# A change to a kernel

A Trainium2 kernel in raw Bass. Each change is traced through the code before it is run; then its result is given, and at the end why.

## The inputs

From the reference program:

~~~python
D_MODEL = 1024
BATCH = 1
SEQ = 256
DEPTH = 2
N_BRANCH = 4
A_HEADS = 4
A_HEAD_DIM = 128
A_WIDTH = A_HEADS * A_HEAD_DIM
IDX_HEADS = 4
IDX_DIM = 64
TOPK_MAX = 256
CB_WIDTH = 512
CB_CONV = 31
CC_WIDTH = 512
CC_CONV = 3
SB_HEADS = 4
SB_HEAD_DIM = 128
SB_WIDTH = SB_HEADS * SB_HEAD_DIM
D_FF = 2816
FFN_CONV = 3
ROPE_THETA = 500000.0
ROT_FRACTION_DIV = 4
BLOCK_Q = 128
NORM_EPS = 1e-6
SPLIT_SIZES = (A_WIDTH, A_WIDTH, A_WIDTH, IDX_HEADS * IDX_DIM, IDX_DIM, IDX_HEADS,
               2 * CB_WIDTH, 3 * CC_WIDTH, 3 * SB_WIDTH, N_BRANCH * D_MODEL)
N_IN = sum(SPLIT_SIZES)
RMS_EPS = 1e-6
Q_BLOCK = 128
MLA_HEADS = 4
MLA_NOPE = 64
MLA_ROPE = 32
MLA_V = 64
MLA_Q_LORA = 256
MLA_KV_LORA = 128
MLA_WIDTH = MLA_HEADS * MLA_V
ROPE_THETA_2 = 10000.0
GDN_HEADS = 4
GDN_DK = 128
GDN_DV = 128
GDN_CONV = 4
GDN_CHUNK = 64
GDN_WIDTH = GDN_HEADS * GDN_DV
MOBA_HEADS = 4
MOBA_DH = 64
MOBA_BLOCK = 256
MOBA_TOPK = 3
MOBA_WIDTH = MOBA_HEADS * MOBA_DH
T5_BUCKETS = 32
def setup_inputs(seed=0):
    out = dict(first_inputs(seed))
    for name, value in second_inputs(seed + 1).items():
        if name != "x":
            out[name + "_2"] = value
    return out
def setup_inputs(seed=0):
    import zlib
    import numpy as np
    out = dict(_drawn_inputs(seed))
    spreads = {}
    factors = {'g_qa': 6.894,
     'g_ka': 6.419,
     'cb_ln_b': 5.441,
     'norm_w_2': 8.0,
     'mla_q_norm_2': 8.0,
     'mla_w_uq_2': 2.901,
     'mla_kv_norm_2': 8.0,
     'gdn_norm_w_2': 8.0,
     't5_table_2': 4.911,
     'final_norm_w_2': 2.782}
    for name, (base, spread) in spreads.items():
        noise = np.random.default_rng([zlib.crc32(name.encode()), seed]).standard_normal(out[name].shape)
        drawn = base * np.exp(spread * noise) if base else spread * noise
        out[name] = __import__('jax').numpy.asarray(drawn.astype(out[name].dtype))
    for name, factor in factors.items():
        out[name] = (out[name] * factor).astype(out[name].dtype)
    return out
~~~

## The kernel

This version passes the check below. Parts that the changes do not touch are left out, as marked.

~~~python
from contextlib import ExitStack
import numpy as np
import concourse.bass as bass
from concourse import mybir
F32 = mybir.dt.float32
F32R = mybir.dt.float32r
I32 = mybir.dt.int32
ALU = mybir.AluOpType
ACT = mybir.ActivationFunctionType
AX = mybir.AxisListType
P = 128
S = 256
D = 1024
L = 2
# ... lines 15 to 17 left out
PART = 2 * 512
NPART = 4
# ... lines 20 to 49 left out
def mix0(l):
    return l * (MIX_PARTS + FFN_PARTS)
def ffn0(l):
    return mix0(l) + MIX_PARTS
def two0(l):
    return mix0(L) + l * TWO_PARTS
# ... lines 56 to 75 left out
def by_place(plan):
    out = {}
    for task, places in plan.items():
        for step, place in enumerate(places):
# ... lines 80 to 85 stand in the diff
    def run(self, steps):
        for task, step in steps:
            g, due = self.programs.get(task, (None, None))
# ... lines 89 to 94 left out
        self.sems, self.table, self.bank, self.left = sems, {}, {}, {}
        self.first = True
# ... lines 97 to 99 left out
    def up(self, name):
        self.count[name] += 1
        return self.sems[name], 1
    def now(self, name):
        return self.sems[name], self.count[name]
    def put(self, name, *key):
        self.table[key] = self.now(name)
    def at(self, *key):
        return self.table.get(key, (None, 0)) if self.first else self.table[key]
# ... lines 109 to 114 left out
SEMS = ("hi.a", "lo.v", "first.p", "second.p", "init.v",
        "norm.a", "norm.v", "norm.g", "norm.p", "mix.a", "mix.v", "ffn.a", "ffn.v", "two.a", "two.v",
        "tables.v", "tables.a", "tables.p", "conv.p", "conv.a", "conv.v", "conv.g",
        "indexer.p", "indexer.a", "indexer.v", "indexer.g", "sparse.p", "sparse.a", "sparse.v", "sparse.g",
# ... lines 119 to 125 stand in the diff
        def sb(name, shape, dt=F32):
            return ctx.enter_context(nc.sbuf_tensor(name, shape, dt))
        def sem(name):
            return ctx.enter_context(nc.semaphore("s_" + name.replace(".", "_")))
        banks = [ctx.enter_context(nc.psum_tensor(f"bank{i}", [P, 512], F32)) for i in range(8)]
        ring = sb("ring", [P, NSLOT, SLOT])
        whi = sb("whi", [P, NPART, PART], F32R)
        wlo = sb("wlo", [P, NPART, PART], F32R)
# ... lines 134 to 136 left out
        hhi = sb("hhi", [P, 8, S], F32R)
        hlo = sb("hlo", [P, 8, S], F32R)
# ... lines 139 to 143 left out
        xn = sb("xn", [P, 2, D])
        st = sb("st", [P, 512])
        sgb = sb("sgb", [P, 4, S])
        tab = sb("tab", [32, 4])
        ptb = sb("ptb", [P, 3, 4, 128])
        pt = [[ptb[:, 0], None], [ptb[:, 1], ptb[:, 2]]]
        first = ExitStack()
        fhi = first.enter_context(nc.sbuf_tensor("fhi", [P, 2, 4, S], F32R))
        flo = first.enter_context(nc.sbuf_tensor("flo", [P, 2, 4, S], F32R))
        w1 = first.enter_context(nc.sbuf_tensor("w1", [P, 18568], F32))
        first.close()
        second = ExitStack()
        second.enter_context(nc.sbuf_tensor("below", [P, 13312], F32))
# ... lines 157 to 174 left out
        def cols(h):
            return slice(h * P, h * P + P)
# ... lines 177 to 189 left out
        toepS = part1(13320, 512)[0:4]
        rt = blocks(part1(14344, 192))
        gains = part1(15368, 640)
# ... lines 193 to 198 stand in the diff
        fy, fsg = A1.rearrange("p (c s) -> p c s", c=4), B1.rearrange("p (c s) -> p c s", c=4)
        F = [(fhi[:, q], flo[:, q]) for q in range(2)]
        big = part2(0, 8192)
# ... lines 202 to 223 left out
        qc, kc, vc = (c4(big[:, o * S:(o + 4) * S]) for o in (8, 12, 16))
# ... lines 225 to 253 left out
        SEM = {n: sem(n) for n in SEMS}
        DMA = {n: sem("dma_" + n) for n in DMAS}
        s_slot = [sem(f"slot{i}") for i in range(NSLOT)]
        V = Values(SEM)
        up, now, put, at = V.up, V.now, V.put, V.at
# ... lines 259 to 261 left out
        def prm(name, layer, a0=0, a1=None):
            o, n = PL[name]
            o += layer * NPL
            return par[:, o + a0:o + (n if a1 is None else a1)]
# ... lines 266 to 272 left out
        ident = con("ident")
# ... lines 274 to 320 left out
        def part_raw(j):
            i, k0, k1, c0, c1 = parts[j]
            _, k, n = loads[i]
            return ring[:, i % NSLOT, 0:k * n].rearrange("p (k n) -> p k n", k=k)[:, k0:k1, c0:c1]
        def part_of(buf, j):
            _, k0, k1, c0, c1 = parts[j]
            return buf[:, j % NPART, 0:(k1 - k0) * (c1 - c0)].rearrange("p (k n) -> p k n", k=k1 - k0)
# ... lines 328 to 330 left out
            def take(self, e, kind, *key):
                b = self.turn[kind] % 4 + (4 if kind == "s" else 0)
                self.turn[kind] += 1
                for left in V.left.get(self.held[b], {}).values():
                    e.wait_ge(*left)
                self.held[b], V.bank[key] = key, b
                return banks[b]
        def bank(*key):
            return banks[V.bank.get(key, 0)]
        def leave(name, *key):
            V.left.setdefault(key, {})[name] = now(name)
        def tensor(e):
            ps = Banks()
            def group(o, pairs, start=True, stop=True):
                for i, (l_, r_) in enumerate(pairs):
                    done = e.matmul(o, l_, r_, start=start and i == 0, stop=stop and i == len(pairs) - 1)
                return done
            def turn(o, i_):
                n = i_.shape[0]
# ... lines 350 to 364 stand in the diff
                if mid:
                    mid()
                low_ready(j)
                for u in range(n):
                    o = held[u // 2][:, (u % 2) * S:(u % 2) * S + S]
                    for k in range(kn):
                        done = e.matmul(o, wl[:, k, cols(u)], sh[:, k0 + k, :], start=False, stop=closes,
                                        skip_group_check=True)
                done.then_inc(*up("second.p"))
            def toks(j, held, n, src, k0, opens, closes, mid=None):
                wh, wl = part_of(whi, j), part_of(wlo, j)
                sh, sl = src
                kn = wh.shape[1]
                e.wait_ge(SEM["hi.a"], j + 1)
                for u in range(2):
                    for k in range(kn):
                        for s_ in (sh, sl):
                            done = e.matmul(held[u][:, 0:n], s_[:, k0 + k, cols(u)], wh[:, k, 0:n], stop=False,
                                            start=opens and k == 0 and s_ is sh, skip_group_check=True)
                done.then_inc(*up("first.p"))
                if mid:
                    mid()
                low_ready(j)
                for u in range(2):
                    for k in range(kn):
# ... lines 390 to 406 stand in the diff
                    bk = ps.take(e, "s", tag, "lg", l, tb, hp)
                    for j in range(2):
                        h = hp + 2 * j if rowtiles else 2 * hp + j
                        done = group(bk[:, j * nk:(j + 1) * nk], [(qT(h, tb), kT(h, 0, nk))])
# ... lines 411 to 538 left out
            hh = (hhi, hlo)
            def mix_p(l):
# ... lines 541 to 544 left out
                def between(j):
                    return lambda: side.run(MIX_AT.get(2 * (j - mix0(l)), ()))
                def behind(j):
                    side.run(MIX_AT.get(2 * (j - mix0(l)) + 1, ()))
                for name, kind, n, _ in MIX_IN:
# ... lines 550 to 557 stand in the diff
                for key, _, name, q in BRANCHES:
                    for hf in range(2):
                        held = [ps.take(e, "m", name, "gate", l, hf, i) for i in range(2)]
                        for i in range(4):
                            chans(j, held, 4, hh, 2 * i, i == 0, i == 3, between(j))
# ... lines 563 to 565 left out
                        held = [ps.take(e, "m", name, l, hf, i) for i in range(2)]
                        if key == "ya":
                            e.wait_ge(*at(key, l, 0))
                            e.wait_ge(*at(key, l, 1))
                        else:
                            e.wait_ge(*at(key, l))
                        for i in range(2):
                            chans(j, held, 4, F[q], 2 * i, i == 0, i == 1, between(j))
                            behind(j)
# ... lines 575 to 586 stand in the diff
                def down(j, i6, n):
# ... lines 588 to 594 stand in the diff
                j = ffn0(l)
                for i6 in range(6):
                    n = 4 if i6 < 5 else 2
# ... lines 598 to 611 stand in the diff
                    bk = ps.take(e, "s", "bias", h)
                    e.wait_ge(DMA["bi"], 64)
                    e.wait_ge(DMA["fl"], 16)
                    group(bk[:, 0:S], [(bufB[:, 0:128], bufA[:, h * S:(h + 1) * S])]).then_inc(*up("bias.p"))
# ... lines 616 to 735 left out
            def delta_p(l):
# ... lines 737 to 795 left out
                for c in range(4):
# ... lines 797 to 814 left out
                    if c:
                        for h in range(4):
                            e.matmul(bko[:, h * 64:h * 64 + 64], Sst[h], qg[:, h, tc], start=h == 0, stop=False,
                                     skip_group_check=True)
# ... lines 819 to 827 left out
                    for h in range(4):
                        done = e.matmul(bko[:, h * 64:h * 64 + 64], Ut[rows, tb, cols(h)],
                                        AT[rows, tb, h * P + 64 * hf:h * P + 64 * hf + 64], start=c == 0, stop=True,
                                        skip_group_check=True)
# ... lines 832 to 851 left out
            def two_p(l):
# ... lines 853 to 856 left out
                def between(j):
                    return lambda: side.run(TWO_AT.get(2 * (j - two0(l)), ()))
                def behind(j):
                    side.run(TWO_AT.get(2 * (j - two0(l)) + 1, ()))
                for name, _, _ in TWO_IN:
                    if name == "ba":
                        bk = ps.take(e, "m", name, l)
                        wh, wl = part_of(whi, j), part_of(wlo, j)
# ... lines 865 to 873 left out
                        done.then_inc(*up("second.p"))
                        j += 1
                    elif name == "cvg":
                        heldv = [ps.take(e, "m", "cv", l, i) for i in range(2)]
                        heldg = ps.take(e, "m", "cg", l)
                        for i in range(4):
                            values_and_gate(j, heldv, heldg, 2 * i, i == 0, i == 3, between(j))
                            behind(j)
                            j += 1
# ... lines 883 to 894 stand in the diff
                acc = {}
# ... lines 896 to 908 stand in the diff
                for half_ in range(2):
                    w_ = (wh, wl)[half_]
                    for u in range(4):
                        for k in range(2):
                            for s_ in ((hhi, hlo) if half_ == 0 else (hhi,)):
# ... lines 914 to 930 left out
        def scalar(e):
            cut = [0]
            def split_hi(j):
# ... lines 934 to 938 left out
                if j >= NPART:
                    e.wait_ge(SEM["first.p"], j - NPART + 1)
                    e.wait_ge(*at("lo", j - NPART))
                e.activation(part_of(whi, j), part_raw(j), ACT.Copy).then_inc(*up("hi.a"))
            def split_to(j):
                while cut[0] <= j:
# ... lines 945 to 973 stand in the diff
                for h in range(4):
                    e.activation(g[:, h], g[:, h], ACT.Exp, bias=st[:, s0 + h:s0 + h + 1],
                                 accum_out=st[:, s0 + 4 + h:s0 + 5 + h]).then_inc(*up(name))
                put(name, tag, "exp", l, tb)
            def probsT_a(name, l, tag, war):
                for tb in range(2):
# ... lines 980 to 983 left out
                    e.activation(pt[tb][0].rearrange("p h k -> p (h k)"), bk[:, :], ACT.Copy).then_inc(*up(name))
# ... lines 985 to 1013 left out
            def indexer_a(l):
                yield 0
                for tb in range(2):
                    e.wait_ge(*at("ibuf", l, tb))
                    e.activation(mk[:, tb, 0:64], ibuf[:, tb, 256:320], ACT.Square,
                                 accum_out=st[:, 16 + 2 * tb:17 + 2 * tb]).then_inc(*up("indexer.a"))
# ... lines 1020 to 1057 left out
            def stick_a(l):
# ... lines 1059 to 1081 left out
                for g in range(2):
# ... lines 1083 to 1085 left out
                    e.activation(F[0][0][:, 2 * g:2 * g + 2], two(bk[:, :]), ACT.Copy).then_inc(*up("stick.a"))
                    put("stick.a", "yd", "hi", l, g)
            def short_a(l):
                yield 3
                e.wait_ge(*at("cgate", l))
# ... lines 1091 to 1097 stand in the diff
                def copies(name, dst_of, scale=None):
                    for i in range(2):
                        bk = bank(name, l, i)
# ... lines 1101 to 1104 left out
                        e.activation(dst, bk[:, 0:dst.shape[1]], ACT.Copy, **kw).then_inc(*up("mix.a"))
# ... lines 1106 to 1149 left out
                for n_b, (key, bi, name, _) in enumerate(BRANCHES):
                    for hf in range(2):
# ... lines 1152 to 1170 left out
                        if n_b == 3 and hf == 1:
                            for q in range(2):
                                if q == 0:
                                    e.wait_ge(*at(name, "gate", l, hf))
                                e.wait_ge(*at("merged", l, 3, q))
                                e.activation(hhi[:, 2 * q:2 * q + 2], mer1[:, 2 * q:2 * q + 2], ACT.Copy).then_inc(*up("mix.a"))
                                put("mix.a", "mhi", l, q)
                        for i in range(2):
                            side.run(MIX_AT.get(2 * (j - mix0(l)), ()))
                            split_to(j + 4)
                            side.run(MIX_AT.get(2 * (j - mix0(l)) + 1, ()))
                            j += 1
                for q in range(2, 4):
# ... lines 1184 to 1190 stand in the diff
                j = ffn0(l)
                for i6 in range(6):
                    n = 4 if i6 < 5 else 2
                    for i in range(4):
                        split_to(j + 4)
                        j += 1
                    for i in range(n // 2):
                        bk = bank("gate", l, i6, i)
                        if i == 0:
                            e.wait_ge(*at("gate", l, i6))
                        e.wait_ge(*(at("gtaps", l, i6 - 1, i) if i6 else at("gpad", l)))
                        e.activation(gpad[:, i, :, 2:258], two(bk[:, :]), ACT.Copy).then_inc(*up("ffn.a"))
# ... lines 1203 to 1207 left out
                    e.wait_ge(*at("gtaps", l, i6, n // 2 - 1))
                    e.activation(fsg[:, 0:n], fy[:, 0:n], ACT.Sigmoid).then_inc(*up("ffn.a"))
                    put("ffn.a", "fsig", l, i6)
                    for i in range(n // 2):
                        e.wait_ge(*at("fy", l, i6, i))
                        if i6 > 1:
                            e.wait_ge(*at("down", l, i6 - 2, 1))
                        e.activation(F[i6 % 2][0][:, 2 * i:2 * i + 2], fy[:, 2 * i:2 * i + 2], ACT.Copy).then_inc(*up("ffn.a"))
                        put("ffn.a", "f", "hi", l, i6, i)
# ... lines 1217 to 1225 stand in the diff
                    for p_ in range(2):
                        e.wait_ge(*at("taps", l, tag, p_))
                        if i and p_ == 0:
                            e.wait_ge(*at(("kc", "qc")[i - 1], l))
                        e.activation(flat(sgb[:, 2 * p_:2 * p_ + 2]), flat((kc, qc, vc)[i][:, 2 * p_:2 * p_ + 2]),
# ... lines 1231 to 1260 left out
            def latent_a(l):
                yield 0
                for tb in range(2):
                    s0 = 16 + 8 * tb
                    e.wait_ge(*at("m0", "in", l, tb))
                    e.activation(mtmp[:, tb, 0:256], m0[:, tb, 0:256], ACT.Square,
                                 accum_out=st[:, s0:s0 + 1]).then_inc(*up("latent.a"))
                    e.activation(bufC[:, 512 + 128 * tb:640 + 128 * tb], m0[:, tb, 256:384], ACT.Square,
                                 accum_out=st[:, s0 + 1:s0 + 2]).then_inc(*up("latent.a"))
# ... lines 1270 to 1273 left out
                for c in range(2):
                    e.activation(cqT[:, c], bk[:, c * S:c * S + S], ACT.Copy,
                                 scale=prm("qn2", l, c, c + 1)).then_inc(*up("latent.a"))
# ... lines 1277 to 1372 left out
            def two_a(l):
                for k, name in enumerate(("mla_w_uq_2", "mla_w_ukv_2")):
                    src = a[name][l].rearrange("(k p) n -> p k n", p=P) if k == 0 else a[name][l]
# ... lines 1376 to 1388 left out
                for n, (name, _, _) in enumerate(TWO_IN):
# ... lines 1390 to 1418 left out
                    elif name == "cqk":
                        for i, dst in enumerate((cq, ck)):
                            if i == 0:
                                e.wait_ge(*at(name, "done", l))
                            e.activation(flat(dst), bank(name, l, i)[:, :], ACT.Copy,
                                         scale=(0.125, 1.0)[i]).then_inc(*up("two.a"))
                            leave("two.a", name, l, i)
                        put("two.a", "cqk", "in", l)
                    elif name == "cvg":
                        for tb in range(2):
                            if tb == 0:
                                e.wait_ge(*at(name, "done", l))
                            e.activation(cv[:, tb], bank("cv", l, tb)[:, 0:256], ACT.Copy).then_inc(*up("two.a"))
# ... lines 1432 to 1438 left out
                if l == L - 1:
                    e.wait_ge(*at("mla", "out", "in", l, 1))
                    e.dma_start(bufA, a["final_w"]).then_inc(DMA["fn"], 16)
                e.wait_ge(*at("z", "done", l))
# ... lines 1443 to 1449 stand in the diff
                    j += 1
            e.dma_start(posi[:, :], a["pos"]).then_inc(DMA["pos"], 16)
            e.dma_start(tab[:, :], a["t5_table_2"]).then_inc(DMA["tab"], 16)
# ... lines 1453 to 1465 stand in the diff
                c = slice(512 * nh, 512 * nh + 512)
                e.wait_ge(*at("y", 0, nh))
                e.dma_start(out[0, 0:P, c], xn[:, 0, c]).then_inc(DMA["out"], 16)
        def vector(e):
            def split_lo(j):
                if j >= len(parts):
                    return
                e.wait_ge(SEM["hi.a"], j + 1)
                if j >= NPART:
                    e.wait_ge(SEM["second.p"], j - NPART + 1)
                e.tensor_tensor(part_of(wlo, j), part_raw(j), part_of(whi, j), ALU.subtract).then_inc(*up("lo.v"))
                put("lo.v", "lo", j)
            cut = [0]
            def split_to(j):
# ... lines 1480 to 1507 stand in the diff
                e.tensor_tensor(tmp[:, 0], x1, c, ALU.mult).then_inc(*up(name))
                e.tensor_tensor(tmp[:, 1], x2, s_, ALU.mult).then_inc(*up(name))
                e.tensor_tensor(tmp[:, 2], x2, c, ALU.mult).then_inc(*up(name))
                e.tensor_tensor(tmp[:, 3], x1, s_, ALU.mult).then_inc(*up(name))
                e.wait_ge(*now(name))
                e.tensor_tensor(x1, tmp[:, 0], tmp[:, 1], ALU.subtract).then_inc(*up(name))
# ... lines 1514 to 1541 left out
            def tables_v(l):
# ... lines 1543 to 1570 left out
                for which in range(2):
                    yield 1 + 2 * which
                    src = ang
# ... lines 1574 to 1775 left out
            def short_v(l):
# ... lines 1777 to 1793 left out
                e.tensor_tensor(yc, yc, gbS, ALU.mult).then_inc(*up(name))
                put(name, "cgate", l)
# ... lines 1796 to 1811 stand in the diff
                for name, _, _, _ in MIX_IN:
                    for i in range(4):
                        side.run(MIX_AT.get(2 * (j - mix0(l)), ()))
                        split_to(j + 4)
                        side.run(MIX_AT.get(2 * (j - mix0(l)) + 1, ()))
# ... lines 1817 to 1835 left out
                def low_v(q):
                    e.wait_ge(*at("mhi", l, q))
                    e.tensor_tensor(hlo[:, 2 * q:2 * q + 2], mer1[:, 2 * q:2 * q + 2], hhi[:, 2 * q:2 * q + 2],
                                    ALU.subtract).then_inc(*up("mix.v"))
                    put("mix.v", "mlo", l, q)
                for n_b, (key, bi, name, _) in enumerate(BRANCHES):
                    for hf in range(2):
# ... lines 1843 to 1855 left out
                        for i in range(2):
# ... lines 1857 to 1870 left out
                                e.tensor_tensor(m2, m2, g2, ALU.add).then_inc(*up("mix.v"))
                                put("mix.v", "merged", l, n_b, q)
# ... lines 1873 to 1884 stand in the diff
                put("ffn.v", "gpad", l)
                for i6 in range(6):
                    n = 4 if i6 < 5 else 2
                    for i in range(4):
                        split_to(j + 4)
                        j += 1
                    for i in range(n // 2):
                        last = [None] * 2
                        e.wait_ge(*at("gpad", l, i6, i))
# ... lines 1894 to 1911 left out
                    e.wait_ge(*at("up", l, i6))
                    e.wait_ge(*now("ffn.v"))
                    for i in range(n // 2):
                        y2 = fy[:, 2 * i:2 * i + 2]
                        e.tensor_tensor(y2, y2, two(bank("up", l, i6, i)[:, :]), ALU.mult).then_inc(*up("ffn.v"))
                        leave("ffn.v", "up", l, i6, i)
                        put("ffn.v", "fy", l, i6, i)
                        e.wait_ge(*at("f", "hi", l, i6, i))
                        e.tensor_tensor(F[i6 % 2][1][:, 2 * i:2 * i + 2], y2, F[i6 % 2][0][:, 2 * i:2 * i + 2],
                                        ALU.subtract).then_inc(*up("ffn.v"))
                        put("ffn.v", "f", l, i6, i)
# ... lines 1923 to 1932 stand in the diff
                    e.wait_ge(*at("bias", h))
                    e.tensor_copy(bia[:, h, :], bank("bias", h)[:, 0:S]).then_inc(*up("bias.v"))
# ... lines 1935 to 2190 left out
            def outs_v(l):
                for step, c in enumerate(OUT_ORDER):
                    yield step
                    y2 = yT[:, 2 * c:2 * c + 2]
                    if c in (1, 2):
                        hi, lo = hhi[:, 2 * c:2 * c + 2], hlo[:, 2 * c:2 * c + 2]
# ... lines 2197 to 2205 left out
            def two_v(l):
# ... lines 2207 to 2223 left out
                        four_taps(l, ("kc", "qc", "vc").index(name), 0)
# ... lines 2225 to 2229 left out
                        put("two.v", "mgs", l)
                for i in range(2):
                    if i == 0:
# ... lines 2233 to 2262 stand in the diff
                    put("norm.v", "y", tb, nh)
        def gpsimd(e):
# ... lines 2265 to 2273 stand in the diff
                root("conv.g", st[:, 14:16], st[:, 12:14], 2)
                put("conv.g", "crs", l)
            def indexer_g(l):
# ... lines 2277 to 2328 left out
            e.wait_ge(SEM["init.v"], 2)
# ... lines 2330 to 2336 left out
            norm_g("out", 0)
        def sync(e):
            def issue(i):
# ... lines 2340 to 2346 stand in the diff
            issue(1)
            issue(2)
            e.dma_start(cst[:, 128:NCN], a["consts"][:, 128:NCN]).then_inc(DMA["c"], 16)
# ... lines 2350 to 2353 left out
            for nh in range(2):
                c = slice(512 * nh, 512 * nh + 512)
                e.wait_ge(*at("y", 1, nh))
                e.dma_start(out[0, P:2 * P, c], xn[:, 1, c]).then_inc(DMA["out"], 16)
# ... lines 2358 to 2361 left out
        V.first = False
# ... lines 2363 to 2381 left out
    def put(name, m):
        o, w = CN[name]
        c[0:m.shape[0], o:o + w] = m
# ... lines 2385 to 2415 left out
    return c, oh, np.ascontiguousarray(np.eye(P, dtype=np.float32)[::-1])
def pack_params(a):
    cols = []
# ... lines 2419 to 2460 left out
~~~

## The check

Each version is built for the chip and then run in the instruction-level simulator with its race detector on. The run must end, and the outputs must be finite and agree with the reference within bounds. A version can fail by a data race, a semaphore race, a deadlock, NaN or inf, wrong values, a read of memory that it has not written, or a refusal by the build. The simulator fills memory that was never written with NaN and refuses most reads of bytes that still belong to an earlier tile.

## Change 1, to the kernel above

~~~diff
--- before.py
+++ after.py
@@ -80,6 +80,7 @@
             out.setdefault(place, []).append((task, step))
     return out
 MIX_AT, TWO_AT = by_place(MIX_PLAN), by_place(TWO_PLAN)
+NORM_STEPS = ((0, 0), (0, 1), (1, 0), (1, 1), (0, 2), (1, 2), (0, 3), (1, 3))
 class Tasks:
     def __init__(self, **programs):
         self.programs = {n: (g, next(g, None)) for n, g in programs.items()}
@@ -119,7 +120,7 @@
         "stick.p", "stick.a", "stick.v", "short.a", "short.v", "bias.p", "bias.v", "taps.a", "taps.v",
         "decay.p", "decay.a", "decay.v", "latent.p", "latent.a", "latent.v", "latent.g",
         "outs.a", "outs.v", "others.p", "others.a", "others.v", "others.g", "delta.p", "delta.a", "delta.v", "delta.g")
-DMAS = ("x", "id", "c", "p", "pos", "tab", "gn", "sc", "bi", "fl", "u", "fn", "out")
+DMAS = ("x0", "x1", "id", "c", "p", "pos", "tab", "gn", "sc", "bi", "fl", "u", "fn", "out")
 def build(nc, a, out):
     ctx = ExitStack()
     with ctx:
@@ -193,6 +194,7 @@
         mer1 = c4(part1(16008, 2048))
         qk = [heads(A1, 8), heads(B1, 8)]
         vA = blocks(vAf)
+        diag = xn[:, :, 0:P]
         xnf = xn[:, :, :].rearrange("p t n -> p (t n)")
         qkT = c4(xnf)
         wk, rl = mer1[:, 4:6, :], mer1[:, 0:4, :]
@@ -350,15 +352,19 @@
                 return e.transpose(o, i_, ident[0:n, 0:n])
             def low_ready(j):
                 e.wait_ge(*at("lo", j))
-            def chans(j, held, n, src, k0, opens, closes, mid=None):
+            def chans(j, held, n, src, k0, opens, closes, mid=None, normed=None):
                 wh, wl = part_of(whi, j), part_of(wlo, j)
                 sh, sl = src
                 kn = wh.shape[1]
                 e.wait_ge(SEM["hi.a"], j + 1)
-                for u in range(n):
-                    o = held[u // 2][:, (u % 2) * S:(u % 2) * S + S]
-                    for k in range(kn):
-                        for s_ in (sh, sl):
+                if normed:
+                    e.wait_ge(*at("hhi", *normed, 1, k0 // 2))
+                for s_ in (sh, sl):
+                    if normed and s_ is sl:
+                        e.wait_ge(*at("hlo", *normed, 1, k0 // 2))
+                    for u in range(n):
+                        o = held[u // 2][:, (u % 2) * S:(u % 2) * S + S]
+                        for k in range(kn):
                             done = e.matmul(o, wh[:, k, cols(u)], s_[:, k0 + k, :], stop=False, skip_group_check=True,
                                             start=opens and k == 0 and s_ is sh and u % 2 == 0)
                 done.then_inc(*up("first.p"))
@@ -390,17 +396,41 @@
                         done = e.matmul(held[u][:, 0:n], sh[:, k0 + k, cols(u)], wl[:, k, 0:n], start=False, stop=closes,
                                         skip_group_check=True)
                 done.then_inc(*up("second.p"))
+            def last_pair(j, acc, src, k0, tag, l):
+                sh, sl = src
+                for tb in range(2):
+                    for nh in range(2):
+                        wh, wl = part_of(whi, j + nh), part_of(wlo, j + nh)
+                        if tb == 0:
+                            e.wait_ge(SEM["hi.a"], j + nh + 1)
+                        for k in range(2):
+                            for s_ in (sh, sl):
+                                done = e.matmul(acc[nh][tb][:, :], s_[:, k0 + k, cols(tb)], wh[:, k, :], start=False,
+                                                stop=False, skip_group_check=True)
+                        if tb == 0:
+                            low_ready(j + nh)
+                        else:
+                            done.then_inc(*up("first.p"))
+                        for k in range(2):
+                            done = e.matmul(acc[nh][tb][:, :], sh[:, k0 + k, cols(tb)], wl[:, k, :], start=False, stop=True,
+                                            skip_group_check=True)
+                        if tb == 0:
+                            done.then_inc(*up("norm.p"))
+                            put("norm.p", "acc", tag, l, tb, nh)
+                        else:
+                            done.then_inc(*up("second.p"))
+                            put("second.p", "acc", tag, l, tb, nh)
             def norm_p(name, l):
-                e.wait_ge(DMA["id"], 16)
-                for c in range(0, 8, 2):
-                    bk = ps.take(e, "m", "nT", name, l, c)
-                    for j in range(2):
-                        for tb in range(2):
-                            if j == 0:
-                                e.wait_ge(*at("xn", name, l, tb, c // 4))
-                            done = turn(bk[:, j * S + tb * P:j * S + tb * P + P], xn[:, tb, cols(c + j)])
-                    done.then_inc(*up("norm.p"))
-                    put("norm.p", "nT", name, l, c)
+                for tb in range(2):
+                    for g in range(2):
+                        bk = ps.take(e, "s" if (name, l) == ("two", 1) else "m", "nT", name, l, tb, g)
+                        if g == 0:
+                            e.wait_ge(*at("diag", name, l, tb))
+                        for i in range(4):
+                            c = 4 * (i // 2) + 2 * g + i % 2
+                            done = group(bk[:, cols(i)], [(x[:, tb, cols(c)], diag[:, tb])])
+                        done.then_inc(*up("norm.p"))
+                        put("norm.p", "nT", name, l, tb, g)
             def logits_p(name, l, tb, tag, qT, kT, rowtiles=False):
                 nk = P * (tb + 1)
                 for hp in range(2):
@@ -550,8 +580,9 @@
                     held = [ps.take(e, "m", name, l, i) for i in range(2)]
                     for i in range(4):
                         if name == "glu_b":
-                            e.wait_ge(*at("h", "mix", l, i))
-                        (chans if kind == "chans" else toks)(j, held, n, hh, 2 * i, i == 0, i == 3, between(j))
+                            chans(j, held, n, hh, 2 * i, i == 0, i == 3, between(j), ("mix", l))
+                        else:
+                            (chans if kind == "chans" else toks)(j, held, n, hh, 2 * i, i == 0, i == 3, between(j))
                         behind(j)
                         j += 1
                     put("second.p", name, l)
@@ -575,12 +606,13 @@
                             j += 1
                         put("second.p", name, l, hf)
                 acc = [ps.take(e, "s", "merge", l, i) for i in range(4)]
-                for c in range(4):
+                for c in range(3):
                     e.wait_ge(*at("mlo", l, c))
                     for nh in range(2):
-                        toks(j, [acc[nh], acc[2 + nh]], 512, hh, 2 * c, c == 0, c == 3)
+                        toks(j, [acc[nh], acc[2 + nh]], 512, hh, 2 * c, c == 0, False)
                         j += 1
-                        put("second.p", "merge", l, nh)
+                e.wait_ge(*at("mlo", l, 3))
+                last_pair(j, [[acc[nh], acc[2 + nh]] for nh in range(2)], hh, 6, "mix", l)
             def ffn_p(l):
                 norm_p("ffn", l)
                 acc = [ps.take(e, "s", "down", l, i) for i in range(4)]
@@ -588,7 +620,7 @@
                     for k in range(0, n, 2):
                         e.wait_ge(*at("f", l, i6, k // 2))
                         for nh in range(2):
-                            toks(j, [acc[nh], acc[2 + nh]], 512, F[i6 % 2], k, i6 == 0 and k == 0, i6 == 5)
+                            toks(j, [acc[nh], acc[2 + nh]], 512, F[i6 % 2], k, i6 == 0 and k == 0, False)
                             j += 1
                             put("second.p", "down", l, i6, nh)
                     return j
@@ -598,14 +630,14 @@
                     for name in ("gate", "up"):
                         held = [ps.take(e, "m", name, l, i6, i) for i in range((n + 1) // 2)]
                         for i in range(4):
-                            if i6 == 0 and name == "gate":
-                                e.wait_ge(*at("h", "ffn", l, i))
-                            chans(j, held, n, hh, 2 * i, i == 0, i == 3)
+                            chans(j, held, n, hh, 2 * i, i == 0, i == 3,
+                                  normed=("ffn", l) if i6 == 0 and name == "gate" else None)
                             j += 1
                         put("second.p", name, l, i6)
                     if i6:
                         j = down(j, i6 - 1, 4)
-                down(j, 5, 2)
+                e.wait_ge(*at("f", l, 5, 0))
+                last_pair(j, [[acc[nh], acc[2 + nh]] for nh in range(2)], F[1], 0, "ffn", l)
             def bias_p(l):
                 for h in range(4):
                     yield h
@@ -883,12 +915,11 @@
                     else:
                         held = [ps.take(e, "m", name, l, i) for i in range(1 if name == "mg" else 2)]
                         for i in range(4):
-                            if name == "kc":
-                                e.wait_ge(*at("h", "two", l, i))
                             if name == "m0":
                                 toks(j, held, 416, hh, 2 * i, i == 0, i == 3, between(j))
                             else:
-                                chans(j, held, 2 * len(held), hh, 2 * i, i == 0, i == 3, between(j))
+                                chans(j, held, 2 * len(held), hh, 2 * i, i == 0, i == 3, between(j),
+                                      ("two", l) if name == "kc" else None)
                             behind(j)
                             j += 1
                     put("second.p", name, "done", l)
@@ -896,13 +927,15 @@
                 for n, c in enumerate(OUT_ORDER):
                     e.wait_ge(*at("fin", l, c))
                     src, k0 = {0: (W0, 0), 3: (W3, 0)}.get(c, (hh, 2 * c))
+                    if n == 3:
+                        last_pair(j, acc, src, k0, "two", l)
+                        continue
                     for nh in range(2):
                         if n == 0:
                             acc[nh] = [ps.take(e, "m", "wout", l, 2 * tb + nh) for tb in range(2)]
-                        toks(j, acc[nh], 512, src, k0, n == 0, n == 3, between(j))
+                        toks(j, acc[nh], 512, src, k0, n == 0, False, between(j))
                         behind(j)
                         j += 1
-                        put("second.p", "wout", l, nh)
             def values_and_gate(j, hv, hg, k0, opens, closes, mid):
                 wh, wl = part_of(whi, j), part_of(wlo, j)
                 e.wait_ge(SEM["hi.a"], j + 1)
@@ -945,29 +978,30 @@
                     split_hi(cut[0])
                     cut[0] += 1
             def square_a(name, l, x_in):
-                for tb, nh in ((0, 0), (1, 0), (0, 1), (1, 1)):
-                    c = slice(512 * nh, 512 * nh + 512)
-                    q = 2 * tb + nh
-                    e.wait_ge(*x_in(tb, nh))
-                    e.activation(xn[:, tb, c], x[:, tb, c], ACT.Square, scale=1.0 / 32,
-                                 accum_out=st[:, q:q + 1]).then_inc(*up("norm.a"))
-                put("norm.a", "xsq", name, l)
-            def norm_a(name, l, gname, x_in):
+                for tb in range(2):
+                    for nh in range(2):
+                        c = slice(512 * nh, 512 * nh + 512)
+                        q = 2 * tb + nh
+                        e.wait_ge(*x_in(tb, nh))
+                        e.activation(xn[:, tb, c], x[:, tb, c], ACT.Square, scale=1.0 / 32,
+                                     accum_out=st[:, q:q + 1]).then_inc(*up("norm.a"))
+                    put("norm.a", "xsq", name, l, tb)
+            def norm_a(name, l, gname, x_in, j0):
                 square_a(name, l, x_in)
-                for nh in range(2):
-                    c = slice(512 * nh, 512 * nh + 512)
-                    if nh == 0:
-                        e.wait_ge(*at("xrs", name, l))
-                    e.activation(xn[:, 1, c], x[:, 1, c], ACT.Copy, scale=st[:, 7:8]).then_inc(*up("norm.a"))
-                    put("norm.a", "xn", name, l, 1, nh)
                 e.wait_ge(DMA["p"], 16)
-                for c in range(0, 8, 2):
-                    bk = bank("nT", name, l, c)
-                    e.wait_ge(*at("nT", name, l, c))
+                for tb, s in NORM_STEPS:
+                    bk = bank("nT", name, l, tb, s % 2)
+                    if s < 2:
+                        e.wait_ge(*at("nT", name, l, tb, s % 2))
+                    else:
+                        e.wait_ge(*at("hlo", name, l, tb, s - 2))
                     for j in range(2):
-                        e.activation(hhi[:, c + j], bk[:, j * S:j * S + S], ACT.Copy,
-                                     scale=prm(gname, l, c + j, c + j + 1)).then_inc(*up("norm.a"))
-                    put("norm.a", "hhi", name, l, c)
+                        c = 2 * s + j
+                        e.activation(hhi[:, c, cols(tb)], bk[:, cols(2 * (s // 2) + j)], ACT.Copy,
+                                     scale=prm(gname, l, c, c + 1)).then_inc(*up("norm.a"))
+                    put("norm.a", "hhi", name, l, tb, s)
+                    if tb == 1:
+                        split_to(j0 + s)
             def probs_a(name, l, tb, tag, lg, s0):
                 g = heads(lg[tb])[:, :, 0:P * (tb + 1)]
                 e.wait_ge(*at(tag, "max", l, tb))
@@ -1091,7 +1125,6 @@
                 e.activation(F[1][0], yc, ACT.Copy).then_inc(*up("short.a"))
                 put("short.a", "yc", "hi", l)
             def mix_a(l):
-                split_to(mix0(l) + 3)
                 j = mix0(l)
                 side = Tasks(conv=conv_a(l), indexer=indexer_a(l), sparse=sparse_a(l), stick=stick_a(l), short=short_a(l),
                              **({"tables": tables_a(l)} if l == 0 else {}))
@@ -1184,7 +1217,7 @@
                     e.wait_ge(*at("merged", l, 3, q))
                     e.activation(hhi[:, 2 * q:2 * q + 2], mer1[:, 2 * q:2 * q + 2], ACT.Copy).then_inc(*up("mix.a"))
                     put("mix.a", "mhi", l, q)
-                for i in range(8):
+                for i in range(6):
                     split_to(j + 4)
                     j += 1
             def ffn_a(l):
@@ -1217,9 +1250,6 @@
                     for i in range(4 if i6 else 0):
                         split_to(j + 4)
                         j += 1
-                for i in range(2):
-                    split_to(j + 4)
-                    j += 1
             def taps_a(l):
                 for i, tag in enumerate(("kc", "qc", "vc")):
                     yield 2 * i
@@ -1443,7 +1473,7 @@
                 e.wait_ge(*at("mgs", l))
                 for i in range(2):
                     silu_a(i, "z", l, i)
-                for i in range(8):
+                for i in range(6):
                     side.run(TWO_AT.get(2 * (j - two0(l)), ()))
                     split_to(j + 4)
                     side.run(TWO_AT.get(2 * (j - two0(l)) + 1, ()))
@@ -1453,13 +1483,14 @@
             e.dma_start(A1[0:32, 0:512], a["onehot"]).then_inc(DMA["tab"], 16)
             e.dma_start(gains, a["gains"]).then_inc(DMA["gn"], 16)
             for l in range(L):
-                norm_a("mix", l, "g_mix", lambda tb, nh: at("x", "ffn", l - 1, tb, nh) if l else (DMA["x"], 16))
+                norm_a("mix", l, "g_mix", lambda tb, nh: at("x", "ffn", l - 1, tb, nh) if l else
+                       (DMA[("x0", "x1")[tb]], 16), mix0(l))
                 mix_a(l)
-                norm_a("ffn", l, "g_ffn", lambda tb, nh: at("x", "mix", l, tb, nh))
+                norm_a("ffn", l, "g_ffn", lambda tb, nh: at("x", "mix", l, tb, nh), ffn0(l))
                 ffn_a(l)
             for l in range(L):
                 norm_a("two", l, "norm2", lambda tb, nh: at("x", "two", l - 1, tb, nh) if l else
-                       at("x", "ffn", L - 1, tb, nh))
+                       at("x", "ffn", L - 1, tb, nh), two0(l))
                 two_a(l)
             square_a("out", 0, lambda tb, nh: at("x", "two", L - 1, tb, nh))
             for nh in range(2):
@@ -1480,28 +1511,49 @@
                 while cut[0] <= j:
                     split_lo(cut[0])
                     cut[0] += 1
-            def sums_v(name, l):
-                e.wait_ge(*at("xsq", name, l))
-                e.scalar_tensor_tensor(out=st[:, 4:6], in0=st[:, 0:4:2], scalar=1e-6, in1=st[:, 1:4:2], op0=ALU.add,
-                                       op1=ALU.add).then_inc(*up("norm.v"))
-                put("norm.v", "xss", name, l)
-            def norm_v(name, l, gname):
-                sums_v(name, l)
-                for nh in range(2):
-                    c = slice(512 * nh, 512 * nh + 512)
-                    if nh == 0:
-                        e.wait_ge(*at("xrs", name, l))
-                    e.tensor_scalar(xn[:, 0, c], x[:, 0, c], st[:, 6:7], None, ALU.mult).then_inc(*up("norm.v"))
-                    put("norm.v", "xn", name, l, 0, nh)
-                for c in range(0, 8, 2):
-                    bk = bank("nT", name, l, c)
-                    e.wait_ge(*at("hhi", name, l, c))
+            def add_v(name, l, what, tag, tb, nh):
+                xs = x[:, tb, nh * 512:nh * 512 + 512]
+                key = (what, l, 2 * tb + nh)
+                e.wait_ge(*at("acc", tag, l, tb, nh))
+                e.tensor_tensor(xs, bank(*key)[:, :], xs, ALU.add).then_inc(*up(name))
+                leave(name, *key)
+                put(name, "x", tag, l, tb, nh)
+            def sums_v(name, l, tb):
+                e.wait_ge(*at("xsq", name, l, tb))
+                e.scalar_tensor_tensor(out=st[:, 4 + tb:5 + tb], in0=st[:, 2 * tb:2 * tb + 1], scalar=1e-6,
+                                       in1=st[:, 2 * tb + 1:2 * tb + 2], op0=ALU.add, op1=ALU.add).then_inc(*up("norm.v"))
+                put("norm.v", "xss", name, l, tb)
+            def ends_v(name, l, adds):
+                if adds:
+                    for tb, nh in ((0, 0), (0, 1), (1, 0)):
+                        add_v(adds[0], adds[3], adds[1], adds[2], tb, nh)
+                sums_v(name, l, 0)
+                if adds:
+                    add_v(adds[0], adds[3], adds[1], adds[2], 1, 1)
+            def norm_v(name, l, gname, adds, j0):
+                ends_v(name, l, adds)
+                def diag_v(tb):
+                    e.wait_ge(*at("xrs", name, l, tb))
+                    if (name, l, tb) == ("mix", 0, 0):
+                        e.wait_ge(DMA["id"], 16)
+                    e.tensor_scalar(diag[:, tb], ident, st[:, 6 + tb:7 + tb], None, ALU.mult).then_inc(*up("norm.v"))
+                    put("norm.v", "diag", name, l, tb)
+                diag_v(0)
+                sums_v(name, l, 1)
+                for n, (tb, s) in enumerate(NORM_STEPS):
+                    if n == 1:
+                        diag_v(1)
+                    bk = bank("nT", name, l, tb, s % 2)
+                    e.wait_ge(*at("hhi", name, l, tb, s))
                     for j in range(2):
-                        e.scalar_tensor_tensor(out=hlo[:, c + j], in0=bk[:, j * S:j * S + S],
-                                               scalar=prm(gname, l, c + j, c + j + 1), in1=hhi[:, c + j], op0=ALU.mult,
+                        c = 2 * s + j
+                        e.scalar_tensor_tensor(out=hlo[:, c, cols(tb)], in0=bk[:, cols(2 * (s // 2) + j)],
+                                               scalar=prm(gname, l, c, c + 1), in1=hhi[:, c, cols(tb)], op0=ALU.mult,
                                                op1=ALU.subtract).then_inc(*up("norm.v"))
-                    leave("norm.v", "nT", name, l, c)
-                    put("norm.v", "h", name, l, c // 2)
+                    leave("norm.v", "nT", name, l, tb, s % 2)
+                    put("norm.v", "hlo", name, l, tb, s)
+                    if tb == 1:
+                        split_to(j0 + s)
             def rope_v(name, v, nh, hd, cos, sin, tmp):
                 x1, x2 = v[:, :, 0:hd], v[:, :, hd:2 * hd]
                 c, s_ = bc(cos, [P, nh, hd]), bc(sin, [P, nh, hd])
@@ -1796,16 +1848,7 @@
                 e.wait_ge(*at("yc", "hi", l))
                 e.tensor_tensor(F[1][1], yc, F[1][0], ALU.subtract).then_inc(*up(name))
                 put(name, "yc", l)
-            def add_v(name, l, what, tag, nh):
-                e.wait_ge(*at(*what, nh))
-                for tb in range(2):
-                    xs = x[:, tb, nh * 512:nh * 512 + 512]
-                    key = (what[0], l, 2 * tb + nh)
-                    e.tensor_tensor(xs, bank(*key)[:, :], xs, ALU.add).then_inc(*up(name))
-                    leave(name, *key)
-                    put(name, "x", tag, l, tb, nh)
             def mix_v(l):
-                split_to(mix0(l) + 3)
                 j = mix0(l)
                 side = Tasks(conv=conv_v(l), indexer=indexer_v(l), sparse=sparse_v(l), stick=stick_v(l), short=short_v(l),
                              **({"tables": tables_v(l)} if l == 0 else {}))
@@ -1873,12 +1916,9 @@
                             if n_b == 3 and hf:
                                 low_v(q)
                         put("mix.v", "gated", l, 2 * n_b + hf)
-                for c in range(4):
-                    for nh in range(2):
-                        split_to(j + 4)
-                        j += 1
-                        if c == 3:
-                            add_v("mix.v", l, ("merge", l), "mix", nh)
+                for i in range(6):
+                    split_to(j + 4)
+                    j += 1
             def ffn_v(l):
                 j = ffn0(l)
                 e.memset(gpad[:, :, :, 0:2], 0.0).then_inc(*up("ffn.v"))
@@ -1923,10 +1963,6 @@
                     for i in range(4 if i6 else 0):
                         split_to(j + 4)
                         j += 1
-                for nh in range(2):
-                    split_to(j + 4)
-                    j += 1
-                    add_v("ffn.v", l, ("down", l, 5), "ffn", nh)
             def bias_v(l):
                 for h in range(4):
                     yield h
@@ -2233,30 +2269,31 @@
                         e.wait_ge(*at("M", l, 5, 1))
                     silu_v(zs[:, 2 * i:2 * i + 2], i, "z", l, i)
                 put("two.v", "zs", l)
-                for i in range(8):
+                for i in range(6):
                     side.run(TWO_AT.get(2 * (j - two0(l)), ()))
                     split_to(j + 4)
                     side.run(TWO_AT.get(2 * (j - two0(l)) + 1, ()))
                     j += 1
-                    if i > 5:
-                        add_v("two.v", l, ("wout", l), "two", i - 6)
             e.memset(onesb[:, :], 1.0).then_inc(*up("init.v"))
             e.memset(mhalf[:, :], -0.5).then_inc(*up("init.v"))
             e.memset(glup[:, :, 0:30], 0.0).then_inc(*up("init.v"))
             e.memset(ccp[:, :, 0:2], 0.0).then_inc(*up("init.v"))
             for l in range(L):
-                norm_v("mix", l, "g_mix")
+                norm_v("mix", l, "g_mix", ("ffn.v", "down", "ffn", l - 1) if l else None, mix0(l))
                 mix_v(l)
-                norm_v("ffn", l, "g_ffn")
+                norm_v("ffn", l, "g_ffn", ("mix.v", "merge", "mix", l), ffn0(l))
                 ffn_v(l)
             for l in range(L):
-                norm_v("two", l, "norm2")
+                norm_v("two", l, "norm2", ("two.v", "wout", "two", l - 1) if l else ("ffn.v", "down", "ffn", L - 1), two0(l))
                 two_v(l)
-            sums_v("out", 0)
-            e.wait_ge(*at("xrs", "out", 0))
-            e.wait_ge(DMA["fn"], 16)
-            for nh in range(2):
-                for tb in range(2):
+            ends_v("out", 0, ("two.v", "wout", "two", L - 1))
+            for tb in range(2):
+                if tb:
+                    sums_v("out", 0, 1)
+                else:
+                    e.wait_ge(DMA["fn"], 16)
+                e.wait_ge(*at("xrs", "out", 0, tb))
+                for nh in range(2):
                     c = slice(512 * nh, 512 * nh + 512)
                     e.scalar_tensor_tensor(out=xn[:, tb, c], in0=x[:, tb, c], scalar=st[:, 6 + tb:7 + tb], in1=bufA[:, c],
                                            op0=ALU.mult, op1=ALU.mult).then_inc(*up("norm.v"))
@@ -2265,9 +2302,10 @@
             def root(name, dst, src, n):
                 e.tensor_tensor(dst, src, half(n), ALU.pow).then_inc(*up(name))
             def norm_g(name, l):
-                e.wait_ge(*at("xss", name, l))
-                root("norm.g", st[:, 6:8], st[:, 4:6], 2)
-                put("norm.g", "xrs", name, l)
+                for tb in range(2):
+                    e.wait_ge(*at("xss", name, l, tb))
+                    root("norm.g", st[:, 6 + tb:7 + tb], st[:, 4 + tb:5 + tb], 1)
+                    put("norm.g", "xrs", name, l, tb)
             def conv_g(l):
                 yield 28
                 e.wait_ge(*at("cvr", l))
@@ -2340,7 +2378,8 @@
                 src, k, n = loads[i]
                 e.dma_start(ring[:, i % NSLOT, 0:k * n].rearrange("p (k n) -> p k n", k=k),
                             src).then_inc(s_slot[i % NSLOT], 16)
-            e.dma_start(x[:, :, :], a["x"][0].rearrange("(t p) d -> p t d", p=P)).then_inc(DMA["x"], 16)
+            for tb in range(2):
+                e.dma_start(x[:, tb], a["x"][0, tb * P:tb * P + P]).then_inc(DMA[("x0", "x1")[tb]], 16)
             e.dma_start(cst[:, 0:128], a["consts"][:, 0:128]).then_inc(DMA["id"], 16)
             issue(0)
             e.dma_start(par[:, :], a["params"]).then_inc(DMA["p"], 16)
~~~

### Trace

1. Hunks in order.
- `NORM_STEPS`: the (tb, s) order of the norm.
- `DMAS`: "x" becomes "x0", "x1".
- `diag = xn[:, :, 0:P]`: a view into `xn`.
- `chans`: loops reordered, waits on "hhi"/"hlo" under `normed`.
- `last_pair`: new; parts j and j+1, semaphores first.p, second.p, norm.p.
- `norm_p`: transposes replaced by matmuls of `x` against `diag`, one bank per (tb, g).
- `mix_p`, `ffn_p`, `two_p`: `normed` passed, last two parts moved to `last_pair`.
- `square_a`, `norm_a`: per tb; ScalarE no longer writes scaled `xn`; `split_to(j0 + s)` added.
- `mix_a`, `ffn_a`, `two_a` and the vector twins: trailing split loops shortened.
- `add_v`, `sums_v`, `ends_v`, `norm_v`: per (tb, nh); VectorE writes `diag`.
- Output section, `norm_g` and the load of `x`: per tb.

2. Values of the new norm. `group(bk[:, cols(i)], [(x[:, tb, cols(c)], diag[:, tb])])` gives out[ch, tok] = x[tok, ch]·rs[tok]. Both operands are F32 in SBUF, the form the `bias` group uses with `matmul` loading fp32 weights itself; the output is 128 columns. For g=0, c runs 0, 1, 4, 5; for g=1, 2, 3, 6, 7. The reader at step s uses bank s%2, column block 2(s//2)+j: s=1 gives c=2, 3; s=2 gives blocks 2, 3 of bank 0, c=4, 5; s=3 gives c=6, 7. These match `c = 2 * s + j`. Each matmul is a single group, so a later `start` clears bits only, and the data stays, as the Trainium skill, "PSUM — Partial Sum Buffer", states.

3. `diag` against the squares. Does VectorE write `xn[:, tb, 0:128]` while ScalarE writes the Square output there? `diag_v(tb)` waits "xrs", `norm_g` waits "xss", `sums_v` waits "xsq" for that tb, which is put after both squares. The chain orders them. The next norm's squares follow `add_v`, which waits "acc", an increment on a matmul later than those reading `diag`; matmuls complete in program order by the PSUM page named above. The same wait covers `add_v` overwriting `x`. The lines using `qkT` over `xn` are left out.

4. `x` read by TensorE. Is `x[:, tb]` final? TensorE waits "diag" tb, which descends from "xsq" tb; the squares waited `x_in(tb, nh)` for both nh, or DMA x0/x1 at 16. `ident` is covered by `e.wait_ge(DMA["id"], 16)` before the first `diag_v`, and TensorE inherits it through "diag".

5. Bank sharing in the norm. ScalarE at (0,0) reads bank (0,0); VectorE reads it after "hhi" (0,0); ScalarE returns at (0,2) only after `at("hlo", name, l, tb, s - 2)`. At (1,3) it waits "hlo" (1,1), same bank. VectorE at (0,2) waits "hhi" (0,2). TensorE has finished the bank at "nT". `leave` is overwritten at s=2, 3, so the last read releases the bank, and ScalarE's reads precede it. The two engines alternate on each bank.

6. Bank choice. For ("two", 1) the accumulators "wout" hold all four "m" banks, taken as keys 0, 2, 1, 3, and the norm takes "s" banks, so no cycle arises. For "ffn", "mix" 1 and "two" 0 the accumulators are "s" and the norm takes "m". `acc[nh][tb]` is index 2tb+nh, equal to `key = (what, l, 2 * tb + nh)` in all three callers. `add_v` reads one bank while TensorE may still write another.

7. Split counts. In `mix_a` the last loop runs 6 trips from j = ffn0−8, reaching `split_to(ffn0+1)`... trip 5 has j = ffn0−3, so the target is ffn0+1. `split_hi(ffn0+1)` waits first.p ≥ ffn0−2, that is part ffn0−3, the last `toks` of c=2. `last_pair` needs parts ffn0−2, ffn0−1, already split. In `norm_a`, s=0, 1 do nothing; s=2 splits ffn0+2, waiting first.p ≥ ffn0−1, raised at tb=1, nh=0 of `last_pair`, after the final read of that `whi` slot. VectorE's `split_lo(ffn0+2)` waits second.p ≥ ffn0−1, raised after the last `wl` read. first.p and second.p each rise once per part, in order. In `ffn_a` the last trip has j = end−3, the same pattern. None of these waits depends on the norm, so the counts close.

8. Deadlock in the norm. ScalarE: square tb0 needs adds (0,0), (0,1); square tb1 needs add (1,1). VectorE: three adds, `sums_v` 0 (needs square tb0 only), add (1,1), `diag_v(0)`, `sums_v` 1, step (0,0), `diag_v(1)`. Step (0,0) needs "hhi" (0,0), which needs "nT" (0,0), from "diag" 0. TensorE waits "diag" 1 only after both tb=0 groups. In mix 0, `split_to(0)` comes after (1,0) on both engines, and ScalarE's `lo` wait applies from j ≥ 4. Every wait points backwards.

9. `hhi`/`hlo` readers. `chans` with k0=2i waits "hhi" (1, i) and "hlo" (1, i). (0, s) precedes (1, s) in `NORM_STEPS` on the same counting semaphore, so both token halves are covered. Writers overwrite `hhi` after "nT", later than `last_pair`'s reads. In the reordered loop, u=0 starts bank 0 at k=0; u=1 finds clear bits at k=0 and overwrites; the `sl` pass has no start and adds. Later names run after all four waits.

10. Ordering of `st`. `sums_v` 1 writes st[:,5] and GpSimd's root for tb=0 reads st[:,4], different bytes. The next norm's accumulator writes to st[:,0:4] follow adds which follow, through TensorE's "hlo" waits, the earlier `sums_v`. `diag_v` reads st[:,6+tb] before TensorE proceeds, and the next root comes far down that chain.

11. Removed waits. "merge", "wout" and "down" 5 puts went with the old `add_v`. `at("down", l, i6 - 2, 1)` reaches only i6−2 = 3, still put. Step 1's side tasks: `two_a`/`two_v` loops drop trips 6, 7, and `last_pair` runs no `between`/`behind`. `outs_v` likely yields step 3 before part n=3, as TensorE waited "fin" there already; `TWO_PLAN` is left out, so other tasks at those places are not visible. `MIX_PLAN` for place 0 is also left out. ScalarE's `e.wait_ge(DMA["p"], 16)` stays, and VectorE inherits it through "hhi".

12. Mixed semaphores. norm.p is raised only by TensorE, in order. `add_v` in the norm raises ffn.v, mix.v or two.v, all from VectorE. "acc" for tb=1 uses second.p at the count just taken.

13. Output. For tb=0 VectorE writes `xn[:, 0]` after "xrs" 0, hence after the squares of tb0, while ScalarE may still write `xn[:, 1]`, other bytes. tb=1 waits "xsq" 1 through `sums_v`. "y" (tb, nh) is put for all four, and both stores wait on it. `x[:, 0]` read by VectorE after its own add is ordered through ScalarE's wait and "xsq".

14. Weighing. No printed line shows a certain fault. The riskiest new access is the alternation of ScalarE and VectorE on one "nT" bank, closed by `e.wait_ge(*at("hlo", name, l, tb, s - 2))`; next is `diag` inside `xn`, closed by the "xsq" chain. The remaining risk lies in the unprinted plans and `qkT` uses. The forecast is a pass.

Verdict before the run: it passes the check (chance of passing: 72 in 100).

### Result

The version passed the check.

## Why change 1 passed

A near version failed with a data race:

~~~text
PsumBankConflict: PSUM bank conflict (core 0): DVE READ(bank0) and the earlier Activation READ(bank0) both use PSUM bank 0, partitions 0-31, and nothing orders them: the earlier instruction is Activation instruction #10 and engine DVE is only synchronized with Activation instructions through #9.
Prior Instruction I-11370 : ACT Activation out=[dt.float32r@hhi_set+256:[[2048, 128], [1, 128]]] in=[dt.float32@bank0_set+256:[[512, 128], [1, 128]], 0, dt.float32@par_set+1:[[660, 128], [1, 1]], 0] func=ActivationFunctionType.Copy  update:S[s_norm_a]++1
[cut]
~~~

From that version to this one (the hunks that bear on the fault; 2 others are left out):

~~~diff
--- before.py
+++ after.py
@@ -421,16 +422,14 @@
                             put("second.p", "acc", tag, l, tb, nh)
             def norm_p(name, l):
-                kind = "s" if (name, l) == ("two", 1) else "m"
-                bks = {}
-                for tb in range(2):
-                    e.wait_ge(*at("diag", name, l, tb))
-                    for c in range(0, 8, 2):
-                        if tb == 0:
-                            bks[c] = ps.take(e, kind, "nT", name, l, c)
-                        for j in range(2):
-                            done = group(bks[c][:, j * S + tb * P:j * S + tb * P + P],
-                                         [(x[:, tb, cols(c + j)], diag[:, tb])])
+                for tb in range(2):
+                    for g in range(2):
+                        bk = ps.take(e, "s" if (name, l) == ("two", 1) else "m", "nT", name, l, tb, g)
+                        if g == 0:
+                            e.wait_ge(*at("diag", name, l, tb))
+                        for i in range(4):
+                            c = 4 * (i // 2) + 2 * g + i % 2
+                            done = group(bk[:, cols(i)], [(x[:, tb, cols(c)], diag[:, tb])])
                         done.then_inc(*up("norm.p"))
-                        put("norm.p", "nT", name, l, tb, c)
+                        put("norm.p", "nT", name, l, tb, g)
             def logits_p(name, l, tb, tag, qT, kT, rowtiles=False):
                 nk = P * (tb + 1)
@@ -991,21 +990,17 @@
                 square_a(name, l, x_in)
                 e.wait_ge(DMA["p"], 16)
-                bk = bank("nT", name, l, 0)
-                for tb in range(2):
-                    e.wait_ge(*at("nT", name, l, tb, 0))
+                for tb, s in NORM_STEPS:
+                    bk = bank("nT", name, l, tb, s % 2)
+                    if s < 2:
+                        e.wait_ge(*at("nT", name, l, tb, s % 2))
+                    else:
+                        e.wait_ge(*at("hlo", name, l, tb, s - 2))
                     for j in range(2):
-                        e.activation(hhi[:, j, cols(tb)], bk[:, j * S + tb * P:j * S + tb * P + P], ACT.Copy,
-                                     scale=prm(gname, l, j, j + 1)).then_inc(*up("norm.a"))
-                        put("norm.a", "hhi0", name, l, tb, j)
-                put("norm.a", "hhi", name, l, 0)
-                split_to(j0)
-                for c in range(2, 8, 2):
-                    bk = bank("nT", name, l, c)
-                    e.wait_ge(*at("nT", name, l, 1, c))
-                    for j in range(2):
-                        e.activation(hhi[:, c + j], bk[:, j * S:j * S + S], ACT.Copy,
-                                     scale=prm(gname, l, c + j, c + j + 1)).then_inc(*up("norm.a"))
-                    put("norm.a", "hhi", name, l, c)
-                    split_to(j0 + c // 2)
+                        c = 2 * s + j
+                        e.activation(hhi[:, c, cols(tb)], bk[:, cols(2 * (s // 2) + j)], ACT.Copy,
+                                     scale=prm(gname, l, c, c + 1)).then_inc(*up("norm.a"))
+                    put("norm.a", "hhi", name, l, tb, s)
+                    if tb == 1:
+                        split_to(j0 + s)
             def probs_a(name, l, tb, tag, lg, s0):
                 g = heads(lg[tb])[:, :, 0:P * (tb + 1)]
@@ -1544,29 +1539,20 @@
                     e.tensor_scalar(diag[:, tb], ident, st[:, 6 + tb:7 + tb], None, ALU.mult).then_inc(*up("norm.v"))
                     put("norm.v", "diag", name, l, tb)
-                def low_v(tb):
-                    bk = bank("nT", name, l, 0)
-                    for j in range(2):
-                        e.wait_ge(*at("hhi0", name, l, tb, j))
-                        e.scalar_tensor_tensor(out=hlo[:, j, cols(tb)], in0=bk[:, j * S + tb * P:j * S + tb * P + P],
-                                               scalar=prm(gname, l, j, j + 1), in1=hhi[:, j, cols(tb)], op0=ALU.mult,
-                                               op1=ALU.subtract).then_inc(*up("norm.v"))
                 diag_v(0)
                 sums_v(name, l, 1)
-                low_v(0)
-                diag_v(1)
-                low_v(1)
-                leave("norm.v", "nT", name, l, 0)
-                put("norm.v", "hlo", name, l, 0)
-                split_to(j0)
-                for c in range(2, 8, 2):
-                    bk = bank("nT", name, l, c)
-                    e.wait_ge(*at("hhi", name, l, c))
+                for n, (tb, s) in enumerate(NORM_STEPS):
+                    if n == 1:
+                        diag_v(1)
+                    bk = bank("nT", name, l, tb, s % 2)
+                    e.wait_ge(*at("hhi", name, l, tb, s))
                     for j in range(2):
-                        e.scalar_tensor_tensor(out=hlo[:, c + j], in0=bk[:, j * S:j * S + S],
-                                               scalar=prm(gname, l, c + j, c + j + 1), in1=hhi[:, c + j], op0=ALU.mult,
+                        c = 2 * s + j
+                        e.scalar_tensor_tensor(out=hlo[:, c, cols(tb)], in0=bk[:, cols(2 * (s // 2) + j)],
+                                               scalar=prm(gname, l, c, c + 1), in1=hhi[:, c, cols(tb)], op0=ALU.mult,
                                                op1=ALU.subtract).then_inc(*up("norm.v"))
-                    leave("norm.v", "nT", name, l, c)
-                    put("norm.v", "hlo", name, l, c)
-                    split_to(j0 + c // 2)
+                    leave("norm.v", "nT", name, l, tb, s % 2)
+                    put("norm.v", "hlo", name, l, tb, s)
+                    if tb == 1:
+                        split_to(j0 + s)
             def rope_v(name, v, nh, hd, cos, sin, tmp):
                 x1, x2 = v[:, :, 0:hd], v[:, :, hd:2 * hd]
~~~

The change could most easily have broken where ScalarE and VectorE both read an "nT" bank. The rule comes from the Trainium skill, "PSUM — Partial Sum Buffer": two engines may not touch one bank × quadrant at once, reads against reads and disjoint columns included. The message agrees.

In the near version `put("norm.a", "hhi0", name, l, tb, j)` stood inside the `j` loop, and `low_v` waited for one `j` at a time. The prior instruction I-11370 reads `bank0_set+256`, writes `hhi_set+256` and scales by `par_set+1`. That is the copy for tb=0, j=1, since j·S = 256. VectorE was synchronized only through #9, the copy before it. Its own instruction is cut from the message and is likely the j=0 subtract of `low_v(0)`, reading columns 0 to 127 of the same bank.

In this version `put("norm.a", "hhi", name, l, tb, s)` follows both copies, and VectorE waits for it before reading the bank. ScalarE returns to that bank only after `e.wait_ge(*at("hlo", name, l, tb, s - 2))`. `norm_p` takes one bank per (tb, g), so TensorE has finished a bank at "nT". The near version also wrote tb=1 into the bank holding tb=0; no run shows that pair failing. The original kernel likewise put "hhi" after both copies. Behaviour on the chip: not run.

The trace in hindsight. Step 5 decided it: it followed the "hhi" and "hlo" waits for each bank and found the engines alternating, which is the order the near version lacked.

Several steps rested on left-out lines. Step 2 called both operands F32, though the declaration of `x` is not printed. Step 3 left the uses of `qkT` open. Step 7 assumed one first.p increment per part, which is unprinted for "ba". Step 11 inferred that `outs_v` step 3 falls before the dropped trips 6 and 7, without `TWO_PLAN`. The pass settles these doubts for the simulator only.

To carry over. When a change makes ScalarE and VectorE read one PSUM bank in finer steps, check that each engine's wait covers every access the other can still have in flight on that bank, not only the columns it needs. A semaphore value recorded inside the inner loop releases the second engine too early when the first engine goes on to read that bank in its next pass without waiting for the second.
